# A change to a kernel

A Trainium2 kernel in raw Bass for eight cores. Each change is traced through the code before it is run; then its result is given, and at the end why.

## The inputs

From the reference program:

~~~python
D_MODEL = 1024
BATCH = 8
SEQ = 2048
DEPTH = 1
CTX_LEN = 256
GRID_W = 64
FOURIER_GROUPS = 4
FOURIER_GROUP_DIM = 128
FOURIER_WIDTH = FOURIER_GROUPS * FOURIER_GROUP_DIM
MLA_HEADS = 8
QK_NOPE_DIM = 64
QK_ROPE_DIM = 32
V_HEAD_DIM = 64
Q_LORA_RANK = 256
KV_LORA_RANK = 128
MIX_WIDTH = FOURIER_WIDTH + MLA_HEADS * V_HEAD_DIM
KV_COL = FOURIER_WIDTH + Q_LORA_RANK
IN_WIDTH = FOURIER_WIDTH + Q_LORA_RANK + KV_LORA_RANK + QK_ROPE_DIM
D_FF = -(-8 * D_MODEL // (3 * 256)) * 256
ROPE_BASE = 10000.0
NORM_EPS = 1e-6
Q_BLOCK = 128
def setup_inputs(seed: int = 0) -> dict:
    key = jax.random.key(seed)
    ks = jax.random.split(key, 20)
    f32 = jnp.float32
    def w(k, shape, fan_in):
        return jax.random.normal(k, shape, f32) * fan_in ** -0.5
    def gain(k, shape):
        return 1.0 + 0.1 * jax.random.normal(k, shape, f32)
    return {
        "x": jax.random.normal(ks[0], (BATCH, SEQ, D_MODEL), f32),
        "c": jax.random.normal(ks[1], (BATCH, D_MODEL), f32),
        "ctx": jax.random.normal(ks[2], (BATCH, CTX_LEN, D_MODEL), f32),
        "c_ctx": jax.random.normal(ks[3], (D_MODEL,), f32),
        "w_ada": w(ks[4], (DEPTH, D_MODEL, 6 * D_MODEL), D_MODEL),
        "b_ada": 0.02 * jax.random.normal(ks[5], (DEPTH, 6 * D_MODEL), f32),
        "g_pre_mix": gain(ks[6], (DEPTH, D_MODEL)),
        "g_post_mix": gain(ks[7], (DEPTH, D_MODEL)),
        "g_pre_ffn": gain(ks[8], (DEPTH, D_MODEL)),
        "g_post_ffn": gain(ks[9], (DEPTH, D_MODEL)),
        "w_in": w(ks[10], (DEPTH, D_MODEL, IN_WIDTH), D_MODEL),
        "g_q_a": gain(ks[11], (DEPTH, Q_LORA_RANK)),
        "w_q_b": w(ks[12], (DEPTH, Q_LORA_RANK, MLA_HEADS * (QK_NOPE_DIM + QK_ROPE_DIM)), Q_LORA_RANK),
        "g_kv_a": gain(ks[13], (DEPTH, KV_LORA_RANK)),
        "w_kv_b": w(ks[14], (DEPTH, KV_LORA_RANK, MLA_HEADS * (QK_NOPE_DIM + V_HEAD_DIM)), KV_LORA_RANK),
        "w_fourier": w(ks[15], (DEPTH, FOURIER_GROUPS, FOURIER_GROUP_DIM, FOURIER_GROUP_DIM), FOURIER_GROUP_DIM),
        "w_out": w(ks[16], (DEPTH, MIX_WIDTH, D_MODEL), MIX_WIDTH),
        "w_gate": w(ks[17], (DEPTH, D_MODEL, D_FF), D_MODEL),
        "w_up": w(ks[18], (DEPTH, D_MODEL, D_FF), D_MODEL),
        "w_down": w(ks[19], (DEPTH, D_FF, D_MODEL), D_FF),
    }
~~~

## The kernel

This version passes the check below. Parts that the changes do not touch are left out, as marked.

~~~python
from contextlib import ExitStack
import numpy as np
import ml_dtypes
import concourse.bass as bass
import concourse.mybir as mybir
from concourse.bass_utils import run_bass_kernel_spmd
F32 = mybir.dt.float32
BF16 = mybir.dt.bfloat16
AF = mybir.ActivationFunctionType
ALU = mybir.AluOpType
S = 2048
C = 256
D = 1024
NK = S + C
# ... lines 15 to 17 left out
SCALE = 96.0 ** -0.5
KB = 1024
# ... lines 20 to 28 left out
BLOCKS = [(hf, fb) for hf in range(2) for fb in range(6)]
def cols(fb):
    return 512 if fb < 5 else 256
# ... lines 32 to 39 stand in the diff
        q.append(("F", n))
        q += [("L", k + 2) for k in range(10) if last[k] == n]
        if n % 2 == 1:
            if t - 1 <= 15:
                q += [("X", t - 1), ("S", t - 1)]
# ... lines 45 to 51 stand in the diff
    q += [("Z", t) for t in range(8)]
    for n in range(44, 88):
        q.append(("F", n))
# ... lines 55 to 63 left out
def front():
    def queries(p):
        return [("br", p, gr, v) for gr in range(2) for v in range(2)] + [("bq", p, pr) for pr in range(4)]
# ... lines 67 to 77 stand in the diff
        for b, main in enumerate([("q", p, 0), ("q", p, 1), ("kv", p), ("kr", p), ("u", p, 0), ("u", p, 1), ("u", p, 2), ("u", p, 3)]):
            ev.append(main)
            if b == 0:
                ev += [("S", nt // 2), ("X", nt + 2)]
            if b == 1:
                ev += [("X", nt + 3), ("R", nt // 2 + 1)]
            if b == 3:
                ev += [("nq", p), ("S", nt // 2 + 1)]
            if b == 4:
                ev += [("Nq", p), ("nk", p)]
            if b == 5:
                ev.append(("Nk", p))
            if 2 <= b <= 5 and nt + b - 2 < TILE0[p + 2]:
                ev.append(("t", nt + b - 2))
            if b == 6:
                ev.append(("X", nt + 4))
            if b == 7:
                ev += [("X", nt + 5), ("R", nt // 2 + 2)]
# ... lines 96 to 101 left out
    ev += [("kv", 3), ("S", 8)] + todo[:2] + [("t", 14), ("kr", 3)] + todo[2:4] + [("t", 15), ("nk", 3)] + todo[4:6] + [("t", 16)] + todo[6:8]
    ev += [("Nk", 3), ("t", 17)] + todo[8:]
    todo = keys(3)
    ev += [("q", 4, 0)] + todo[:2] + [("q", 4, 1)] + todo[2:4] + [("kv", 4)] + todo[4:] + [("kr", 4), ("nq", 4), ("u", 4, 0), ("Nq", 4), ("nk", 4)]
    todo = keys(4) + queries(4)
    ev += [("u", 4, 1), ("Nk", 4), ("u", 4, 2)] + todo[:2] + [("u", 4, 3)] + todo[2:]
# ... lines 108 to 118 stand in the diff
        return nc.dram_tensor(name, list(shape), dt, kind="ExternalInput").ap()
    x_d = din("x", [S, D])
    ctx_d = din("ctx", [C, D])
# ... lines 122 to 129 left out
    win_d = din("w_in", [D, 960])
    wqb_d = din("w_q_b", [256, 1024])
    wkv_d = din("w_kv", [128, 1024])
    wf_d = din("w_f", [128, 512])
    wout_d = din("w_out", [D, D])
# ... lines 135 to 157 left out
    win = T("win", [128, 8, 960], BF16, R1 + 20 * KB)
# ... lines 159 to 171 left out
    wp = T("wp", [128, 8, 960], BF16, R6)
    wqb = T("wqb", [128, 2, 1024], BF16, R6 + 15 * KB)
    wkv = T("wkv", [128, 1024], BF16, R6 + 20 * KB)
# ... lines 175 to 194 left out
    p8x, p8o = p7x[0:2], p7x[2:4]
# ... lines 196 to 204 left out
    wout = T("wout", [128, 8, 1024], BF16, R6)
    PT = [T("PT%d" % i, [128, 1024], BF16, R7 + i * 2 * KB) for i in range(3)]
    G1 = T("G1", [128, 1024], F32, R8)
    G2 = T("G2", [128, 1024], F32, R8 + 4 * KB)
    o = R8 + 8 * KB
    wf = T("wf", [128, 4, 128], BF16, o); o += 1024
# ... lines 211 to 218 left out
    Acol = T("Acol", [128, 3, 8], F32, o); o += 96
    gqc = T("gqc", [128, 2], F32, o); o += 32
    gkvc = T("gkvc", [128, 1], F32, o); o += 32
# ... lines 222 to 225 left out
    rstd2 = T("rstd2", [128, 4], F32, o); o += 32
# ... lines 227 to 234 left out
    def pb(b, n=512, p0=0, p1=128):
        return psum[p0:p1, b, 0:n]
# ... lines 237 to 239 left out
        return psum[:, b:b + n, :].rearrange("p a b -> p (a b)").bitcast(BF16).rearrange("p (k t) -> p k t", k=8)
    tpx = [tpv(0, 1), tpv(1, 1)]
    tp7 = tpv(4, 2)
# ... lines 243 to 253 stand in the diff
            before["kv", g] = ("kv", g - 1)
    for g, old in ((1, 0), (2, 1), (4, 2)):
        before["q", g, 0], before["q", g, 1] = ("q", old, 0), ("q", old, 1)
# ... lines 257 to 268 left out
    def ntok(g):
        return C if g == CTX else 512
# ... lines 271 to 273 left out
        g = block_of(i)
        j = i - TILE0[g]
        return xT[g % 2][:, :, j * 128:(j + 1) * 128]
# ... lines 277 to 284 stand in the diff
    l_gate = [sem("l_gate%d" % i) for i in range(2)]
    l_tab, l_alt = sem("l_tab"), sem("l_alt")
    l_p7x = [sem("l_p7x%d" % i) for i in range(4)]
    l_x1 = [sem("l_x1_%d" % i) for i in range(2)]
    l_wg = [sem("l_wg%d" % i) for i in range(2)]
    l_p8x = [sem("l_p8x%d" % i) for i in range(2)]
# ... lines 291 to 297 stand in the diff
    p_kv, a_kvsq, p_kvn, a_kvln, a_kvrs, v_kvn = [sem(n) for n in ("p_kv", "a_kvsq", "p_kvn", "a_kvln", "a_kvrs", "v_kvn")]
    p_kr, v_kr, g_kr = [sem(n) for n in ("p_kr", "v_kr", "g_kr")]
    p_br, v_br, g_rq, p_bq, a_bq, v_bq = [sem(n) for n in ("p_br", "v_br", "g_rq", "p_bq", "a_bq", "v_bq")]
    p_bk, a_bk, v_bk, p_bv, a_bv, v_bv, g_vones = [sem(n) for n in ("p_bk", "a_bk", "v_bk", "p_bv", "a_bv", "v_bv", "g_vones")]
    p_s, a_exp, p_pv, v_den, v_cat = [sem(n) for n in ("p_s", "a_exp", "p_pv", "v_den", "v_cat")]
    v_eo, v_fold, v_end, v_prow, p_ch, v_pq, p_ea, v_ea, p_eb, v_four, p_wfo, v_wfo = [
        sem(n) for n in ("v_eo", "v_fold", "v_end", "v_prow", "p_ch", "v_pq", "p_ea", "v_ea", "p_eb", "v_four", "p_wfo", "v_wfo")]
    p_y, v_yc, v_ysq, a_ysq, g_yms, g_yrs, v_yt, g_x1, v_x1sq, a_x1sq, g_x1ms, g_x1rs, v_x1s, p_tp7, a_h2, v_h2 = [
        sem(n) for n in ("p_y", "v_yc", "v_ysq", "a_ysq", "g_yms", "g_yrs", "v_yt", "g_x1", "v_x1sq", "a_x1sq", "g_x1ms", "g_x1rs", "v_x1s", "p_tp7", "a_h2", "v_h2")]
    p_g, p_up, a_sg, v_act = [sem(n) for n in ("p_g", "p_up", "a_sg", "v_act")]
    p_z, a_zsq, g_zms, g_zrs, v_zt, g_zo, v_zo = [sem(n) for n in ("p_z", "a_zsq", "g_zms", "g_zrs", "v_zt", "g_zo", "v_zo")]
    def pe(e):
        def ada_cols(i, w, nns, b=7):
            cv = psum[:, b, 0:16].rearrange("p (n r) -> p n r", r=2)
            for nn in nns:
                for kc in range(8):
                    m = e.matmul(cv[:, nn, :], lhsT=w[:, kc, nn * 128:(nn + 1) * 128], rhs=sil_bf[:, kc, :], start=kc == 0, stop=kc == 7)
            if nn == 7:
                m.then_inc(p_ada, 1)
        def bias():
            for ch in range(8):
                c0 = ch * 128 if ch < 7 else 832
                for kc in range(8):
                    m = e.matmul(psum[:, bank["C", 0], 16 + ch * 2:18 + ch * 2], lhsT=win[:, kc, c0:c0 + 128], rhs=shb[:, kc, :], start=kc == 0, stop=kc == 7)
            m.then_inc(p_bias, 1)
        def freed(key):
            if key not in before:
                return
            old = before[key]
# ... lines 327 to 334 stand in the diff
                e.wait_ge(a_kvln, g + 1)
            elif kind == "q":
                e.wait_ge(v_qn, 2 * LAT[g] + old[2] + 1)
            elif kind == "kv":
                e.wait_ge(v_kvn, g + 1)
            elif kind == "kr":
                e.wait_ge(v_kr, g + 1)
            elif kind == "u":
                e.wait_ge(v_u if old[2] % 2 else a_u, 2 * LAT[g] + old[2] // 2 + 1)
            elif kind == "br":
                e.wait_ge(v_br, 4 * LAT[g] + 2 * old[2] + old[3] + 1)
            elif kind == "bq":
                e.wait_ge(a_bq, 4 * LAT[g] + old[2] + 1)
                e.wait_ge(v_bq, 4 * LAT[g] + old[2] + 1)
            elif kind == "bk":
                e.wait_ge(a_bk, 4 * g + old[2] + 1)
                e.wait_ge(v_bk, 4 * g + old[2] + 1)
            elif kind == "bv":
                e.wait_ge(v_bv if old[2] % 2 else a_bv, VEVEN[g] + old[2] // 2 + 1)
        def project(key, c0, done):
            g = key[1]
            b, t = bank[key], ntok(g)
            w, c0 = (wpc, c0 - 768) if g == CTX else (wp, c0)
            freed(key)
# ... lines 359 to 364 stand in the diff
        for ev in FRONT_PE:
            kind = ev[0]
            if kind == "t":
                i = ev[1]
# ... lines 369 to 374 stand in the diff
            elif kind == "A":
                e.wait_ge(c_sil, 1)
                e.wait_ge(l_sc, 16)
                ada_cols(0, wsc, range(8), bank[ev])
            elif kind == "C":
                e.wait_ge(l_sh, 16)
                freed(ev)
                ada_cols(1, wsh, range(8), bank[ev])
                e.wait_ge(v_shb, 1)
# ... lines 384 to 389 left out
            elif kind == "kv":
                if ev[1] == CTX:
                    e.wait_ge(a_t, 7)
                    e.wait_ge(v_t, 7)
                    e.wait_ge(g_wpc, 8)
                project(ev, 768, p_kv)
            elif kind == "kr":
# ... lines 397 to 399 left out
            elif kind == "nq":
# ... lines 401 to 404 left out
                for c in range(2):
                    m = e.matmul(pb(bank[ev]), lhsT=ones_bf[:], rhs=sq[:, c, :], start=c == 0, stop=c == 1)
                m.then_inc(p_qn, 1)
            elif kind == "nk":
# ... lines 409 to 411 left out
                e.matmul(pb(bank[ev], ntok(g)), lhsT=ones_bf[:], rhs=sk[:, 0:ntok(g)], start=True, stop=True).then_inc(p_kvn, 1)
            elif kind == "br":
# ... lines 414 to 420 stand in the diff
                m.then_inc(p_br, 1)
            elif kind == "bq":
                e.wait_ge(v_qn, 2 * LAT[ev[1]] + 2)
                freed(ev)
                for rc in range(2):
                    m = e.matmul(pb(bank[ev]), lhsT=wqb[:, rc, ev[2] * 128:(ev[2] + 1) * 128], rhs=qn[:, rc, :], start=rc == 0, stop=rc == 1)
                m.then_inc(p_bq, 1)
# ... lines 428 to 434 stand in the diff
                freed(ev)
                e.matmul(pb(bank[ev]), lhsT=kvn[:, ev[2] * 128:(ev[2] + 1) * 128], rhs=wkv[:, 512:1024], start=True, stop=True).then_inc(p_bv, 1)
        def scores(i):
            h, tq = UNITS[i // 9]
            sb = (i % 2) * 2
            if i == 0:
# ... lines 441 to 444 left out
                e.wait_ge(l_kr, 64)
            if i == 1:
                e.wait_ge(v_qn, 8)
            if i == 6:
                e.wait_ge(a_bk, 20)
                e.wait_ge(v_bk, 20)
                e.wait_ge(l_kr, 80)
            if i % 72 == 0:
                e.wait_ge(a_bq, 4 * (tq + 1))
                e.wait_ge(v_bq, 4 * (tq + 1))
                e.wait_ge(l_rq, 64 * (tq + 1))
# ... lines 456 to 461 left out
        def channels(ci):
# ... lines 463 to 469 left out
            for g in range(4):
                if ci < 16:
                    if ci == 0 and g == 0:
                        e.wait_ge(l_csc, 16)
# ... lines 474 to 510 left out
        def fold_wf(i):
            g, nh = i // 2, i % 2
# ... lines 513 to 519 left out
        def ada_between(i):
# ... lines 521 to 526 left out
            for n, at in GATE_AT.items():
                if at <= i < at + 8:
                    nh = (i - at) // 4
# ... lines 530 to 539 left out
        def y_between(i):
            for t, at in Y_AT.items():
                if at <= i < at + 8:
                    nh, c0 = (i - at) // 4, 2 * ((i - at) % 4)
# ... lines 544 to 594 left out
        for kind, n in SEQ:
# ... lines 596 to 634 left out
            elif kind == "Z":
# ... lines 636 to 640 left out
                if n >= 2:
                    e.wait_ge(v_zt, n - 1)
# ... lines 643 to 648 left out
    def act(e):
# ... lines 650 to 654 left out
        e.wait_ge(l_cvec, 16)
        e.activation(out=sil_bf[:], in_=csil[:], func=AF.Silu).then_inc(c_sil, 1)
        e.wait_ge(c_ones, 1)
        for ev in FRONT:
# ... lines 659 to 678 left out
            elif kind == "q":
                g, c = LAT[ev[1]], ev[2]
                e.wait_ge(p_q, 2 * g + c + 1)
                if g == 0:
                    e.wait_ge(v_bias, 1)
                elif c == 0:
                    e.wait_ge(v_qn, 2 * g)
                e.activation(out=sq[:, c, :], in_=pb(bank[ev]), func=AF.Square, bias=biasc[:, 4 + c, 0:1]).then_inc(a_qsq, 1)
            elif kind == "nq":
                g = LAT[ev[1]]
                e.wait_ge(p_qn, g + 1)
                e.activation(out=rbq[:], in_=pb(bank[ev]), func=AF.Ln, scale=1.0 / 256, bias=epst[:]).then_inc(a_qln, 1)
                e.wait_ge(a_qln, g + 1)
                e.activation(out=rbq[:], in_=rbq[:], func=AF.Exp, scale=-0.5).then_inc(a_qrs, 1)
            elif kind == "kv":
# ... lines 694 to 698 left out
                e.activation(out=sk[:, 0:t], in_=pb(bank[ev], t), func=AF.Square, bias=biasc[:, 6, r:r + 1]).then_inc(a_kvsq, 1)
            elif kind == "nk":
                g, t = ev[1], ntok(ev[1])
                e.wait_ge(p_kvn, g + 1)
                e.activation(out=rbk[:, 0:t], in_=pb(bank[ev], t), func=AF.Ln, scale=1.0 / 128, bias=epst[:]).then_inc(a_kvln, 1)
                e.wait_ge(a_kvln, g + 1)
                e.activation(out=rbk[:, 0:t], in_=rbk[:, 0:t], func=AF.Exp, scale=-0.5).then_inc(a_kvrs, 1)
# ... lines 706 to 711 stand in the diff
                e.wait_ge(p_bq, 4 * g + pr + 1)
                e.activation(out=QTl[g][0:64, 2 * pr, :], in_=pb(bank[ev], 512, 0, 64), func=AF.Copy).then_inc(a_bq, 1)
            elif kind == "bk":
                g, pr = ev[1:]
                e.wait_ge(p_bk, 4 * g + pr + 1)
                e.activation(out=kdst(g, 2 * pr + 1), in_=pb(bank[ev], ntok(g), 64, 128), func=AF.Copy).then_inc(a_bk, 1)
            elif kind == "bv" and ev[2] % 2 == 0:
                g, j = ev[1:]
                e.wait_ge(p_bv, TILE0[g] + j + 1)
                e.activation(out=Vt[:, vtile(g, j), :, 0:64], in_=pb(bank[ev]).rearrange("p (h d) -> p h d", h=8), func=AF.Copy).then_inc(a_bv, 1)
        done = {"y": 0, "X": 0}
        def ynorm(t):
# ... lines 724 to 727 left out
            if done["X"]:
                e.wait_ge(a_x1sq, done["X"])
# ... lines 730 to 734 left out
        def xnorm(t):
# ... lines 736 to 738 left out
            if done["X"]:
                e.wait_ge(a_x1sq, done["X"])
            e.wait_ge(g_x1rs, t - 3)
            done["X"] += 1
            e.activation(out=junk7[:], in_=p7x[c][:], func=AF.Square, scale=1.0 / 32, accum_out=ssq[:, c:c + 1]).then_inc(a_x1sq, 1)
        for i in range(NIT):
            e.wait_ge(p_s, i + 1)
            if i >= 3:
# ... lines 747 to 753 stand in the diff
            elif kind == "T" and n % 2:
                e.wait_ge(p_tp7, n + 1)
                for kc in range(4):
                    e.activation(out=h2T[:, kc, (n - 1) * 128:(n + 1) * 128], in_=tp7[:, kc, :], func=AF.Identity,
                                 scale=Acol[:, 2, kc:kc + 1], bias=modc[:, 3, kc, 0:1]).then_inc(a_h2, 1)
            elif kind == "F":
# ... lines 760 to 763 left out
            elif kind == "Z":
                q = (n % 2) * 2
                for nh in range(2):
                    e.wait_ge(p_z, 2 * n + nh + 1)
                    if n == 0 and nh == 0:
                        e.wait_ge(a_ysq, 10)
                        e.wait_ge(a_x1sq, 10)
                    if n or nh:
                        e.wait_ge(a_zsq, 2 * n + nh)
                    if n >= 2 and nh == 0:
                        e.wait_ge(g_zms, n - 1)
                    e.activation(out=junk7[:, 0:512], in_=pb(q + nh), func=AF.Square, scale=1.0 / 32, accum_out=ssq2[:, q + nh:q + nh + 1]).then_inc(a_zsq, 1)
    def dve(e):
        def cols_of(i, b=7):
# ... lines 778 to 780 left out
            e.wait_ge(l_small, 64)
            e.tensor_tensor(out=modc[:, j, :, 0], in0=cv[:, :, 0], in1=bcols[:, j * 8:(j + 1) * 8], op=ALU.add)
            e.tensor_tensor(out=modc[:, j, :, 1], in0=cv[:, :, 1], in1=bcols[:, j * 8:(j + 1) * 8], op=ALU.add).then_inc(v_ada, 1)
        e.memset(epst[:], EPS)
        e.memset(ones_bf[:], 1.0).then_inc(c_ones, 1)
        for ev in FRONT:
# ... lines 787 to 793 left out
            elif kind == "S":
# ... lines 795 to 798 left out
                e.tensor_scalar(out=xs(i)[:], in0=xst[i % 5][:], scalar1=rstd8[:, i % 8:i % 8 + 1], scalar2=None, op0=ALU.mult).then_inc(v_xs, 1)
            elif kind == "A":
                cols_of(0, bank[ev])
                e.wait_ge(v_ada, 1)
                for r in range(2):
                    e.scalar_tensor_tensor(out=Acol[:, r, :], in0=modc[:, 1, :, r], scalar=1.0, in1=gcols[:, 0, :], op0=ALU.add, op1=ALU.mult).then_inc(v_acol, 1)
# ... lines 805 to 811 stand in the diff
                e.tensor_copy(out=shb[:], in_=modc[:, 0, :, :]).then_inc(v_shb, 1)
# ... lines 813 to 824 stand in the diff
                if ev[1] != CTX:
                    g = LAT[ev[1]]
                    e.wait_ge(l_rope[g % 2], 16 * (g // 2 + 1))
                    if g:
                        e.wait_ge(g_kr, g)
                    e.scalar_tensor_tensor(out=kr1[96:128, :], in0=pb(b, 512, 64, 96), scalar=biasc[64:96, 7, 0:1], in1=ropet[g % 2][64:96, 0, :], op0=ALU.add, op1=ALU.mult)
                    e.scalar_tensor_tensor(out=kr2[96:128, :], in0=pb(b, 512, 96, 128), scalar=biasc[96:128, 7, 0:1], in1=ropet[g % 2][96:128, 1, :], op0=ALU.add, op1=ALU.mult).then_inc(v_kr, 1)
                else:
                    e.wait_ge(l_kr, 48)
                    e.tensor_scalar(out=krs[96:128, 0:C], in0=pb(b, C, 64, 96), scalar1=biasc[64:96, 7, 1:2], scalar2=None, op0=ALU.add).then_inc(v_kr, 1)
            elif kind == "Nq":
                g = LAT[ev[1]]
                e.wait_ge(a_qrs, g + 1)
                if g:
                    e.wait_ge(p_bq, 4 * g)
                for c in range(2):
                    e.scalar_tensor_tensor(out=qn[:, c, :], in0=pb(bank["q", ev[1], c]), scalar=biasc[:, 4 + c, 0:1], in1=rbq[:], op0=ALU.add, op1=ALU.mult).then_inc(v_qn, 1)
            elif kind == "Nk":
# ... lines 843 to 847 left out
                e.scalar_tensor_tensor(out=kvn[:, 0:t], in0=pb(bank["kv", g], t), scalar=biasc[:, 6, r:r + 1], in1=rbk[:, 0:t], op0=ALU.add, op1=ALU.mult).then_inc(v_kvn, 1)
            elif kind == "u" and ev[2] % 2:
                g, c = LAT[ev[1]], ev[2]
                e.wait_ge(p_u, 4 * g + c + 1)
                e.tensor_scalar(out=UT[:, c, g * 512:(g + 1) * 512], in0=pb(bank[ev]), scalar1=biasc[:, c, 0:1], scalar2=None, op0=ALU.add).then_inc(v_u, 1)
            elif kind == "br":
# ... lines 854 to 858 left out
                e.tensor_tensor(out=(rq2 if v else rq1)[:], in0=pb(bank[ev]), in1=ropet[g % 2][:, v, :], op=ALU.mult).then_inc(v_br, 1)
            elif kind == "bq":
                g, pr = LAT[ev[1]], ev[2]
                e.wait_ge(p_bq, 4 * g + pr + 1)
                e.tensor_copy(out=QTl[g][0:64, 2 * pr + 1, :], in_=pb(bank[ev], 512, 64, 128)).then_inc(v_bq, 1)
            elif kind == "bk":
                g, pr = ev[1:]
                e.wait_ge(p_bk, 4 * g + pr + 1)
                e.tensor_copy(out=kdst(g, 2 * pr), in_=pb(bank[ev], ntok(g), 0, 64)).then_inc(v_bk, 1)
            elif kind == "bv" and ev[2] % 2:
                g, j = ev[1:]
                e.wait_ge(p_bv, TILE0[g] + j + 1)
                e.tensor_copy(out=Vt[:, vtile(g, j), :, 0:64], in_=pb(bank[ev]).rearrange("p (h d) -> p h d", h=8)).then_inc(v_bv, 1)
        def fold_ends():
            e.wait_ge(a_u, 8)
# ... lines 874 to 878 left out
            e.tensor_tensor(out=u512[:], in0=UT[:, :, 512], in1=UT[:, :, 1536], op=ALU.add).then_inc(v_end, 1)
# ... lines 880 to 924 left out
        def inverse(u, part):
            sl = slice(part * 128, (part + 1) * 128)
# ... lines 927 to 955 left out
        def gate(n, nh):
            G = G1 if n == 4 else G2
            sl = slice(nh * 512, (nh + 1) * 512)
# ... lines 959 to 964 left out
        def yscale(t):
# ... lines 966 to 968 left out
            e.scalar_tensor_tensor(out=p7t[t % 2][:], in0=p7t[t % 2][:] if t < 6 else pb2(ybank(t)), scalar=rstd2[:, t % 4:t % 4 + 1], in1=G1[:], op0=ALU.mult, op1=ALU.mult).then_inc(v_yt, 1)
        def xscale(t):
# ... lines 971 to 973 left out
            e.tensor_scalar(out=p7xs[t % 4][:], in0=p7x[t % 4][:], scalar1=rstd[:, t % 4:t % 4 + 1], scalar2=None, op0=ALU.mult).then_inc(v_x1s, 1)
# ... lines 975 to 979 left out
        def ysquare(t):
# ... lines 981 to 986 left out
            e.scalar_tensor_tensor(out=junk7[:], in0=p7t[t % 2][:], scalar=1.0 / D, in1=p7t[t % 2][:], op0=ALU.mult, op1=ALU.mult, accum_out=ssq2[:, c:c + 1]).then_inc(v_ysq, 1)
        def xsquare(t):
# ... lines 989 to 993 left out
            e.scalar_tensor_tensor(out=junk7[:], in0=p7x[c][:], scalar=1.0 / D, in1=p7x[c][:], op0=ALU.mult, op1=ALU.mult, accum_out=ssq[:, c:c + 1]).then_inc(v_x1sq, 1)
# ... lines 995 to 1005 left out
        def ada_after(i):
            for n, at in ADA_AT.items():
                if i == at + 7:
                    cols_of(n)
                    if n == 2:
                        e.wait_ge(v_ada, 3)
                        e.scalar_tensor_tensor(out=Acol[:, 2, :], in0=modc[:, 4, :, 0], scalar=1.0, in1=gcols[:, 2, :], op0=ALU.add, op1=ALU.mult).then_inc(v_acol, 1)
            for n, at in GATE_AT.items():
                if i in (at + 3, at + 7):
                    gate(n, (i - at) // 4)
# ... lines 1016 to 1018 left out
        for i in range(NIT):
# ... lines 1020 to 1027 left out
            if i >= 11 and (i - 11) % 9 == 0 or i == NIT - 1:
                u = (i - 8) // 9
                quotient(u)
                if u == 0:
                    fold(2)
                    fold(3)
# ... lines 1034 to 1040 stand in the diff
            elif kind == "T" and n % 2:
                e.wait_ge(p_tp7, n + 1)
                for kc in range(4, 8):
                    e.tensor_scalar(out=h2T[:, kc, (n - 1) * 128:(n + 1) * 128], in0=tp7[:, kc, :], scalar1=Acol[:, 2, kc:kc + 1],
                                    scalar2=modc[:, 3, kc, 0:1], op0=ALU.mult, op1=ALU.add).then_inc(v_h2, 1)
            elif kind == "F":
# ... lines 1047 to 1049 left out
                e.wait_ge(p_up, n + 1)
                if n == 44:
                    e.wait_ge(p_z, 16)
# ... lines 1053 to 1059 stand in the diff
                    e.wait_ge(l_out[n % 2], 16 * (n // 2))
# ... lines 1061 to 1078 stand in the diff
        e.memset(mhalf[:], -0.5).then_inc(g_mhalf, 1)
        e.memset(Vt[:, 0:10, :, 64:128], 1.0).then_inc(g_vones, 1)
        nxs = 0
        for ev in FRONT:
            kind = ev[0]
            if kind == "S":
                i = 2 * ev[1]
                e.wait_ge(a_xrs, ev[1] + 1)
                e.tensor_scalar(out=xs(i)[:], in0=xst[i % 5][:], scalar1=rstd8[:, i % 8:i % 8 + 1], scalar2=1.0, op0=ALU.mult, op1=ALU.mult).then_inc(g_xs, 1)
                nxs = ev[1] + 1
            elif kind == "C":
                e.wait_ge(v_acol, 2)
# ... lines 1091 to 1096 stand in the diff
                e.wait_ge(v_wp, 8)
                e.memset(Vt[:, 10:18, :, 64:128], 1.0).then_inc(g_vones, 1)
            elif kind == "kr" and ev[1] != CTX:
                g = LAT[ev[1]]
                e.wait_ge(v_kr, ev[1] + 1)
                if g:
                    e.wait_ge(l_kr, 16 * ev[1])
                e.wait_ge(g_xs, nxs)
                e.wait_ge(g_wpc, 8)
# ... lines 1106 to 1108 left out
                e.tensor_tensor(out=krs[96:128, :], in0=kr1[96:128, :], in1=kr2[96:128, :], op=ALU.add).then_inc(g_kr, 1)
                e.wait_ge(g_kr, g + 1)
            elif kind == "br" and ev[3] == 1:
# ... lines 1112 to 1114 left out
                if g and gr == 0:
                    e.wait_ge(l_rq, 64 * g)
                e.tensor_tensor(out=Rq4[:, gr, :], in0=rq1[:], in1=rq2[:], op=ALU.add).then_inc(g_rq, 1)
        e.dma_start(out=csc[:], in_=csc_d).then_inc(l_csc, 16)
        e.wait_ge(p_t, 18)
# ... lines 1120 to 1132 stand in the diff
            e.dma_start(out=wst[k % 2][0][:, :, 0:n], in_=wgv[:, :, fb * 512:fb * 512 + n]).then_inc(l_wg[k % 2], 16)
            e.dma_start(out=wst[k % 2][1][:, :, 0:n], in_=wuv[:, :, fb * 512:fb * 512 + n]).then_inc(l_wg[k % 2], 16)
        def root(dst, ms, ms_done, ms_n, done):
            e.wait_ge(ms_done, ms_n)
            e.tensor_tensor(out=dst, in0=ms, in1=mhalf[:], op=ALU.pow).then_inc(done, 1)
        def yroot(t):
# ... lines 1139 to 1145 left out
            e.tensor_scalar(out=rstd2[:, c:c + 1], in0=ssq2[:, c:c + 1], scalar1=EPS, scalar2=1.0, op0=ALU.add, op1=ALU.mult).then_inc(g_yms, 1)
            root(rstd2[:, c:c + 1], rstd2[:, c:c + 1], g_yms, t + 1, g_yrs)
        def xroot(t):
# ... lines 1149 to 1155 left out
            e.tensor_scalar(out=rstd[:, c:c + 1], in0=ssq[:, c:c + 1], scalar1=EPS, scalar2=1.0, op0=ALU.add, op1=ALU.mult).then_inc(g_x1ms, 1)
            root(rstd[:, c:c + 1], rstd[:, c:c + 1], g_x1ms, t + 1, g_x1rs)
        def zroot(t):
            q = (t % 2) * 2
            e.wait_ge(a_zsq, 2 * t + 2)
            if t >= 2:
                e.wait_ge(v_zt, t - 1)
            e.tensor_scalar(out=ssq[:, q:q + 1], in0=ssq2[:, q:q + 1], scalar1=ssq2[:, q + 1:q + 2], scalar2=EPS, op0=ALU.add, op1=ALU.add).then_inc(g_zms, 1)
            root(rstd2[:, q:q + 1], ssq[:, q:q + 1], g_zms, t + 1, g_zrs)
        def residual(t):
            e.wait_ge(v_yt, t + 1)
            e.wait_ge(l_p7x[t % 4], 16 * (t // 4 + 1))
            e.tensor_tensor(out=p7x[t % 4][:], in0=p7x[t % 4][:], in1=p7t[t % 2][:], op=ALU.add).then_inc(g_x1, 1)
# ... lines 1169 to 1172 left out
            yroot(t)
            residual(t)
            xroot(t)
# ... lines 1176 to 1182 stand in the diff
                xroot(n)
            elif kind == "L":
                e.wait_ge(p_up, max(m for m, x in enumerate(SETS) if x[0] == n - 2) + 1)
                load_block(n)
            elif kind == "W":
                e.wait_ge(p_y, 16)
                if n < 3:
                    f0, f1 = ((0, 6), (6, 12), (12, 16))[n]
                    e.dma_start(out=wd0[:, f0:f1, :], in_=wdv[:, f0:f1, :]).then_inc(l_wdn, 16)
                else:
                    e.dma_start(out=wd1[:], in_=wdv[:, 16:22, :]).then_inc(l_wdn, 16)
            elif kind == "Z":
# ... lines 1195 to 1198 left out
                e.wait_ge(v_zt, n + 1)
                e.wait_ge(l_p8x[s], 16 * (n // 2 + 1))
                e.tensor_tensor(out=p8o[s][:], in0=p8o[s][:], in1=p8x[s][:], op=ALU.add).then_inc(g_zo, 1)
    def sp(e):
# ... lines 1203 to 1211 left out
        e.dma_start(out=csil[:], in_=cvecc_d).then_inc(l_cvec, 16)
        e.dma_start(out=ident[:], in_=ident_d).then_inc(l_ident, 16)
        for i in range(4):
            load_x(i)
        e.dma_start(out=gcols[:], in_=g4c_d).then_inc(l_small, 16)
        e.dma_start(out=bcols[:], in_=badac_d).then_inc(l_small, 16)
        e.dma_start(out=gqc[:], in_=gqc_d).then_inc(l_small, 16)
# ... lines 1219 to 1224 stand in the diff
        for ev in FRONT:
            kind = ev[0]
            if kind == "t" and 8 <= ev[1] + 5 < 18:
                load_x(ev[1] + 5)
            elif kind == "Nk":
# ... lines 1230 to 1235 left out
                e.dma_start(out=dst[64:96, :, :], in_=krs[96:128, 0:ntok(g)].unsqueeze(1).to_broadcast([32, 8, ntok(g)])).then_inc(l_kr, 16)
            elif kind == "bq" and ev[2] == 3:
                g = LAT[ev[1]]
                e.wait_ge(g_rq, 2 * g + 2)
                for hl in range(4):
                    e.dma_start(out=QTl[g][64:96, hl:8:4, :], in_=Rq4[hl * 32:(hl + 1) * 32, :, :]).then_inc(l_rq, 16)
                if g + 2 < 4:
                    load_rope(g + 2)
        for i, G, row in ((4, G1, 1), (5, G2, 3)):
            j = ADA[i]
            if i == 4:
                e.wait_ge(v_br, 16)
                e.wait_ge(v_kr, 5)
                e.wait_ge(p_bq, 16)
# ... lines 1250 to 1254 left out
            for nh in range(2):
                e.dma_start(out=tmpb[nh][:], in_=bada_d[j * 1024 + nh * 512:j * 1024 + (nh + 1) * 512].partition_broadcast(128)).then_inc(l_gate[i - 4], 16)
# ... lines 1257 to 1278 left out
        def load_p8(t):
# ... lines 1280 to 1282 left out
            e.dma_start(out=p8x[s][:], in_=x1_d[t * 128:(t + 1) * 128, :]).then_inc(l_p8x[s], 16)
        load_p8(0)
        load_p8(1)
        for t in range(15):
            e.wait_ge(g_zo, t + 1)
            e.dma_start(out=out_d[t * 128:(t + 1) * 128, :], in_=p8o[t % 2][:]).then_inc(l_out[t % 2], 16)
            if t + 2 < 16:
                load_p8(t + 2)
        for nh in range(2):
            e.wait_ge(v_zo, nh + 1)
            sl = slice(nh * 512, (nh + 1) * 512)
# ... lines 1294 to 1335 left out
def _prep(inp, b):
# ... lines 1337 to 1339 left out
    wqb = inp["w_q_b"][0]
# ... lines 1341 to 1345 left out
    wkv = np.concatenate([wkvb[:, :, :64].reshape(128, 512), wkvb[:, :, 64:].reshape(128, 512)], axis=1)
# ... lines 1347 to 1372 left out
~~~

## The check

Each version is built for the chip and then run in the instruction-level simulator with its race detector on. The run must end, and the outputs must be finite and agree with the reference within bounds. A version can fail by a data race, a semaphore race, a deadlock, NaN or inf, wrong values, a read of memory that it has not written, or a refusal by the build. The simulator fills memory that was never written with NaN and refuses most reads of bytes that still belong to an earlier tile.

## Change 1, to the kernel above

~~~diff
--- before.py
+++ after.py
@@ -32,8 +32,8 @@
 SETS = [(k, fi, tq) for k, (hf, fb) in enumerate(BLOCKS) for fi in range(cols(fb) // 128) for tq in range(2)]
 SETS = sorted(SETS[:16], key=lambda x: x[2]) + SETS[16:]
 def sequence():
-    q = [("y", 6), ("y", 7), ("T", 0), ("T", 1), ("T", 2), ("T", 3), ("S", 4), ("S", 5), ("X", 6), ("S", 6), ("F", 0), ("T", 4), ("X", 7), ("S", 7),
-         ("F", 1), ("T", 5), ("F", 2), ("T", 6), ("y", 8), ("F", 3), ("T", 7), ("F", 4)]
+    q = [("y", 6), ("y", 7), ("T", 0), ("T", 1), ("S", 4), ("T", 2), ("T", 3), ("S", 5), ("Y", 6), ("Y", 7), ("X", 6), ("S", 6), ("F", 0), ("T", 4),
+         ("X", 7), ("S", 7), ("F", 1), ("T", 5), ("F", 2), ("T", 6), ("y", 8), ("Y", 8), ("F", 3), ("T", 7), ("F", 4)]
     last = {k: max(n for n, x in enumerate(SETS) if x[0] == k) for k in range(12)}
     t = 9
     for n in range(5, 44):
@@ -45,7 +45,7 @@
             if 8 <= t - 2 <= 15:
                 q.append(("T", t - 2))
             if t < 16:
-                q.append(("y", t))
+                q += [("y", t), ("Y", t)]
             if t in (16, 18, 20, 22):
                 q.append(("W", (t - 16) // 2))
             t += 1
@@ -67,11 +67,11 @@
     def keys(p):
         return [("bk", p, pr) for pr in range(4)] + [("bv", p, j) for j in range(TILE0[p + 1] - TILE0[p])]
     ev = [("X", 0), ("X", 1), ("R", 0), ("S", 0), ("X", 2), ("X", 3), ("R", 1), ("S", 1)] + [("t", i) for i in range(4)] + [("A", 0)]
-    ev += [("q", 0, 0), ("q", 0, 1), ("kv", 0), ("C", 0), ("u", 0, 0), ("u", 0, 1), ("kr", 0), ("nq", 0), ("u", 0, 2), ("Nq", 0), ("nk", 0),
-           ("u", 0, 3), ("Nk", 0), ("W", 0), ("X", 4), ("X", 5), ("R", 2)]
+    ev += [("C", 0), ("u", 0, 0), ("kr", 0), ("q", 0, 0), ("q", 0, 1), ("u", 0, 1), ("kv", 0), ("u", 0, 2), ("W", 0), ("nq", 0), ("u", 0, 3),
+           ("Nq", 0), ("nk", 0), ("Nk", 0)]
     b = queries(0)
-    ev += b[:2] + [("S", 2)] + b[2:4] + [("X", 6), ("X", 7), ("R", 3)] + b[4:5] + [("t", 4)] + b[5:6] + [("S", 3), ("t", 5)] + b[6:]
-    ev += [("X", 8), ("X", 9), ("R", 4), ("t", 6), ("t", 7)]
+    ev += b[:2] + [("X", 4)] + b[2:4] + [("X", 5), ("R", 2)] + b[4:5] + [("S", 2), ("X", 6)] + b[5:6] + [("X", 7), ("R", 3)] + b[6:7]
+    ev += [("S", 3), ("t", 4)] + b[7:] + [("t", 5), ("X", 8), ("X", 9), ("R", 4), ("t", 6), ("t", 7)]
     todo = keys(0)
     for p in (1, 2):
         nt = TILE0[p + 1]
@@ -108,11 +108,12 @@
     return ev
 FRONT = front()
 def front_pe():
-    ev = [x for x in FRONT if x[0] != "C"]
-    at = ev.index(("u", 0, 1)) + 1
-    return ev[:at] + [("C", 0)] + ev[at:]
+    first = [("q", 0, 0), ("q", 0, 1), ("kv", 0), ("kr", 0), ("u", 0, 0), ("u", 0, 1), ("u", 0, 2), ("C", 0), ("u", 0, 3)]
+    ev = [x for x in FRONT if x not in first]
+    at = ev.index(("A", 0)) + 1
+    return ev[:at] + first + ev[at:]
 FRONT_PE = front_pe()
-FILLS = [e for e in FRONT_PE if e[0] in ("A", "C", "kr", "u", "nq", "nk", "br", "bq", "bk", "bv")]
+FILLS = [e for e in FRONT_PE if e[0] in ("A", "kr", "u", "nq", "nk", "br", "bq", "bk", "bv") and e != ("u", 0, 2)]
 def build():
     nc = bass.Bass("TRN2", target_bir_lowering=False)
     def din(name, shape, dt=F32):
@@ -243,11 +244,13 @@
     wada_v = wada_d.rearrange("(kc p) n -> p kc n", p=128)
     wgv = wg_d.rearrange("(kc p) n -> p kc n", p=128)
     wuv = wu_d.rearrange("(kc p) n -> p kc n", p=128)
+    winv = win_d.rearrange("(kc p) n -> p kc n", p=128)
     wdv = wd_d.rearrange("(fc p) n -> p fc n", p=128)
     def rotation(keys, n):
         return {k: (i % n, i // n + 1) for i, k in enumerate(keys)}
     bank = {key: 5 + i % 3 for i, key in enumerate(FILLS)}
     before = {key: FILLS[i - 3] for i, key in enumerate(FILLS) if i >= 3}
+    bank["u", 0, 2], bank["C", 0] = 0, 1
     for g in range(5):
         bank["q", g, 0], bank["q", g, 1], bank["kv", g] = 2, 3, 4
         if g:
@@ -277,8 +280,8 @@
     st = ExitStack()
     def sem(name):
         return st.enter_context(nc.semaphore(name))
-    l_cvec, l_ident, l_small, l_win, l_sc, l_sh, l_wq, l_csc, l_wout, l_wf, l_wdn, l_kr, l_rq = [
-        sem(n) for n in ("l_cvec", "l_ident", "l_small", "l_win", "l_sc", "l_sh", "l_wq", "l_csc", "l_wout", "l_wf", "l_wdn", "l_kr", "l_rq")]
+    l_cvec, l_ident, l_small, l_win, l_winu, l_sc, l_sh, l_wq, l_csc, l_wout, l_wf, l_wdn, l_kr, l_rq = [
+        sem(n) for n in ("l_cvec", "l_ident", "l_small", "l_win", "l_winu", "l_sc", "l_sh", "l_wq", "l_csc", "l_wout", "l_wf", "l_wdn", "l_kr", "l_rq")]
     l_x = [sem("l_x%d" % i) for i in range(5)]
     l_rope = [sem("l_rope%d" % i) for i in range(2)]
     l_wa = [sem("l_wa%d" % i) for i in range(2)]
@@ -291,7 +294,7 @@
     l_out = [sem("l_out%d" % i) for i in range(2)]
     c_ones, c_sil, v_rep, g_mhalf = sem("c_ones"), sem("c_sil"), sem("v_rep"), sem("g_mhalf")
     p_ada, v_ada, v_acol, p_gate, v_gsum, v_gate = [sem(n) for n in ("p_ada", "v_ada", "v_acol", "p_gate", "v_gsum", "v_gate")]
-    v_wp, g_wpc, v_shb, p_bias, v_bias, v_wq, v_wkv = [sem(n) for n in ("v_wp", "g_wpc", "v_shb", "p_bias", "v_bias", "v_wq", "v_wkv")]
+    v_wp, v_wpu, g_wpc, v_shb, p_bias, v_bias, g_wq, g_wkv = [sem(n) for n in ("v_wp", "v_wpu", "g_wpc", "v_shb", "p_bias", "v_bias", "g_wq", "g_wkv")]
     a_xsq, a_xln, a_xrs, g_xs, v_xs, p_t, a_t, v_t = [sem(n) for n in ("a_xsq", "a_xln", "a_xrs", "g_xs", "v_xs", "p_t", "a_t", "v_t")]
     p_u, a_u, v_u = sem("p_u"), sem("a_u"), sem("v_u")
     p_q, a_qsq, p_qn, a_qln, a_qrs, v_qn = [sem(n) for n in ("p_q", "a_qsq", "p_qn", "a_qln", "a_qrs", "v_qn")]
@@ -327,8 +330,6 @@
             kind, g = old[0], old[1]
             if kind == "A":
                 e.wait_ge(v_ada, 1)
-            elif kind == "C":
-                e.wait_ge(v_bias, 1)
             elif kind == "nq":
                 e.wait_ge(a_qln, LAT[g] + 1)
             elif kind == "nk":
@@ -359,6 +360,8 @@
             for kc in range(8):
                 if key == ("q", 0, 0):
                     e.wait_ge(v_wp, kc + 1)
+                if key == ("u", 0, 0):
+                    e.wait_ge(v_wpu, kc + 1)
                 m = e.matmul(pb(b, t), lhsT=w[:, kc, c0:c0 + 128], rhs=xT[g % 2][:, kc, 0:t], start=kc == 0, stop=kc == 7)
             m.then_inc(done, 1)
         e.wait_ge(l_ident, 16)
@@ -369,6 +372,10 @@
                 e.wait_ge(v_xs if i % 2 else g_xs, i // 2 + 1)
                 if i >= 2:
                     e.wait_ge(v_t if i % 2 else a_t, i // 2)
+                if i == 4:
+                    e.wait_ge(a_u, 2)
+                if i == 5:
+                    e.wait_ge(v_bias, 1)
                 for kc in range(8):
                     m = e.transpose(out=tpx[i % 2][:, kc, :], in_=xs(i)[:, kc * 128:(kc + 1) * 128], identity=ident[:])
                 m.then_inc(p_t, 1)
@@ -414,7 +421,7 @@
                 gr, v = ev[2:]
                 b = bank[ev]
                 e.wait_ge(v_qn, 2 * LAT[ev[1]] + 2)
-                e.wait_ge(v_wq, 2)
+                e.wait_ge(g_wq, 2)
                 freed(ev)
                 for rc in range(2):
                     m = e.matmul(pb(b), lhsT=wqb[:, rc, 512 + v * 256 + gr * 128:640 + v * 256 + gr * 128], rhs=qn[:, rc, :], start=rc == 0, stop=rc == 1)
@@ -428,7 +435,7 @@
             elif kind == "bk":
                 g, t = ev[1], ntok(ev[1])
                 e.wait_ge(v_kvn, g + 1)
-                e.wait_ge(v_wkv, 1)
+                e.wait_ge(g_wkv, 1)
                 freed(ev)
                 e.matmul(pb(bank[ev], t), lhsT=wkv[:, ev[2] * 128:(ev[2] + 1) * 128], rhs=kvn[:, 0:t], start=True, stop=True).then_inc(p_bk, 1)
             elif kind == "bv":
@@ -706,6 +713,8 @@
             elif kind == "u" and ev[2] % 2 == 0:
                 g, c = LAT[ev[1]], ev[2]
                 e.wait_ge(p_u, 4 * g + c + 1)
+                if g == 0 and c == 0:
+                    e.wait_ge(v_bias, 1)
                 e.activation(out=UT[:, c, g * 512:(g + 1) * 512], in_=pb(bank[ev]), func=AF.Identity, bias=biasc[:, c, 0:1]).then_inc(a_u, 1)
             elif kind == "bq":
                 g, pr = LAT[ev[1]], ev[2]
@@ -747,7 +756,7 @@
                 e.wait_ge(p_pv, i - 2)
             e.activation(out=PT[i % 3][:], in_=pb2((i % 2) * 2), func=AF.Exp).then_inc(a_exp, 1)
         for kind, n in SEQ:
-            if kind == "y":
+            if kind == "Y":
                 ynorm(n)
             elif kind == "X":
                 xnorm(n)
@@ -805,7 +814,10 @@
                 e.wait_ge(v_acol, 2)
                 e.wait_ge(l_win, 16)
                 for kc in range(8):
-                    e.tensor_scalar(out=wp[:, kc, :], in0=win[:, kc, :], scalar1=Acol[:, 0, kc:kc + 1], scalar2=None, op0=ALU.mult).then_inc(v_wp, 1)
+                    e.tensor_scalar(out=wp[:, kc, 512:960], in0=win[:, kc, 512:960], scalar1=Acol[:, 0, kc:kc + 1], scalar2=None, op0=ALU.mult).then_inc(v_wp, 1)
+                e.wait_ge(l_winu, 16)
+                for kc in range(8):
+                    e.tensor_scalar(out=wp[:, kc, 0:512], in0=win[:, kc, 0:512], scalar1=Acol[:, 0, kc:kc + 1], scalar2=None, op0=ALU.mult).then_inc(v_wpu, 1)
             elif kind == "C":
                 cols_of(1, bank[ev])
                 e.wait_ge(v_ada, 2)
@@ -813,12 +825,6 @@
                 e.wait_ge(p_bias, 1)
                 e.tensor_copy(out=biasc[:], in_=psum[:, bank[ev], 16:32].rearrange("p (n r) -> p n r", r=2)).then_inc(v_bias, 1)
                 e.wait_ge(v_bias, 1)
-            elif kind == "W":
-                e.wait_ge(l_wq, 32)
-                e.wait_ge(l_small, 64)
-                for rc in range(2):
-                    e.tensor_scalar(out=wqb[:, rc, :], in0=wqb[:, rc, :], scalar1=gqc[:, rc:rc + 1], scalar2=SCALE, op0=ALU.mult, op1=ALU.mult).then_inc(v_wq, 1)
-                e.tensor_scalar(out=wkv[:], in0=wkv[:], scalar1=gkvc[:, 0:1], scalar2=None, op0=ALU.mult).then_inc(v_wkv, 1)
             elif kind == "kr":
                 b = bank[ev]
                 e.wait_ge(p_kr, ev[1] + 1)
@@ -1034,7 +1040,7 @@
                     place_ends()
                     replicate()
         for kind, n in SEQ:
-            if kind == "y":
+            if kind == "Y":
                 yscale(n)
             elif kind == "S":
                 xscale(n)
@@ -1053,7 +1059,8 @@
                 e.tensor_tensor(out=act_of(fc)[:, tq * 512:(tq + 1) * 512], in0=sg[n % 2][:], in1=pb(7), op=ALU.mult).then_inc(v_act, 1)
             elif kind == "Z":
                 q = (n % 2) * 2
-                e.wait_ge(g_zrs, n + 1)
+                if n < 15:
+                    e.wait_ge(g_zrs, n + 1)
                 if n < 2:
                     e.wait_ge(l_x1[n % 2], 128)
                 else:
@@ -1061,18 +1068,23 @@
                 if n < 15:
                     e.scalar_tensor_tensor(out=p8o[n % 2][:], in0=pb2(q), scalar=rstd2[:, q:q + 1], in1=G2[:], op0=ALU.mult, op1=ALU.mult).then_inc(v_zt, 1)
                 else:
-                    e.wait_ge(l_p8x[1], 128)
                     for nh in range(2):
                         sl = slice(nh * 512, (nh + 1) * 512)
-                        e.scalar_tensor_tensor(out=p8o[1][:, sl], in0=pb(q + nh), scalar=rstd2[:, q:q + 1], in1=G2[:, sl], op0=ALU.mult, op1=ALU.mult).then_inc(v_zt, 1)
-                        e.wait_ge(v_zt, 16 + nh)
-                        e.tensor_tensor(out=p8o[1][:, sl], in0=p8o[1][:, sl], in1=p8x[1][:, sl], op=ALU.add).then_inc(v_zo, 1)
+                        e.wait_ge(a_zsq, 2 * n + nh + 1)
+                        e.tensor_tensor(out=p8o[1][:, sl], in0=G2[:, sl], in1=pb(q + nh), op=ALU.mult).then_inc(v_zt, 1)
+                    e.wait_ge(l_p8x[1], 128)
+                    e.wait_ge(v_zt, 17)
+                    e.wait_ge(g_zrs, n + 1)
+                    for nh in range(2):
+                        sl = slice(nh * 512, (nh + 1) * 512)
+                        e.scalar_tensor_tensor(out=p8o[1][:, sl], in0=p8o[1][:, sl], scalar=rstd2[:, q:q + 1], in1=p8x[1][:, sl], op0=ALU.mult, op1=ALU.add).then_inc(v_zo, 1)
     def pool(e):
         def load_ada(i, w, done):
             j = ADA[i]
             e.dma_start(out=w[:], in_=wada_v[:, :, j * 1024:(j + 1) * 1024]).then_inc(done, 16)
         load_ada(0, wsc, l_sc)
-        e.dma_start(out=win[:], in_=win_d.rearrange("(kc p) n -> p kc n", p=128)).then_inc(l_win, 16)
+        e.dma_start(out=win[:, :, 512:960], in_=winv[:, :, 512:960]).then_inc(l_win, 16)
+        e.dma_start(out=win[:, :, 0:512], in_=winv[:, :, 0:512]).then_inc(l_winu, 16)
         load_ada(1, wsh, l_sh)
         e.dma_start(out=wqb[:], in_=wqb_d.rearrange("(c p) n -> p c n", p=128)).then_inc(l_wq, 16)
         e.dma_start(out=wkv[:], in_=wkv_d).then_inc(l_wq, 16)
@@ -1091,6 +1103,12 @@
                 e.wait_ge(l_win, 16)
                 for kc in range(8):
                     e.tensor_scalar(out=wpc[:, kc, :], in0=win[:, kc, 768:960], scalar1=Acol[:, 1, kc:kc + 1], scalar2=None, op0=ALU.mult).then_inc(g_wpc, 1)
+            elif kind == "W":
+                e.wait_ge(l_wq, 32)
+                e.wait_ge(l_small, 64)
+                for rc in range(2):
+                    e.tensor_scalar(out=wqb[:, rc, :], in0=wqb[:, rc, :], scalar1=gqc[:, rc:rc + 1], scalar2=SCALE, op0=ALU.mult, op1=ALU.mult).then_inc(g_wq, 1)
+                e.tensor_scalar(out=wkv[:], in0=wkv[:], scalar1=gkvc[:, 0:1], scalar2=1.0, op0=ALU.mult, op1=ALU.mult).then_inc(g_wkv, 1)
             elif kind == "nk" and ev[1] == 0:
                 e.wait_ge(p_bias, 1)
                 e.wait_ge(g_wpc, 8)
@@ -1120,13 +1138,13 @@
         load_ada(2, wring[0], l_wa[0])
         e.wait_ge(p_u, 16)
         load_ada(3, wring[1], l_wa[1])
-        e.wait_ge(p_bq, 16)
-        e.dma_start(out=wout[:], in_=wout_d.rearrange("(kc p) n -> p kc n", p=128)).then_inc(l_wout, 16)
-        e.dma_start(out=wf[:], in_=wf_d.rearrange("d (g m) -> d g m", g=4)).then_inc(l_wf, 16)
         e.wait_ge(p_ada, 3)
         load_ada(4, wring[0], l_wa[0])
         e.wait_ge(p_ada, 4)
         load_ada(5, wring[1], l_wa[1])
+        e.wait_ge(p_bq, 16)
+        e.dma_start(out=wout[:], in_=wout_d.rearrange("(kc p) n -> p kc n", p=128)).then_inc(l_wout, 16)
+        e.dma_start(out=wf[:], in_=wf_d.rearrange("d (g m) -> d g m", g=4)).then_inc(l_wf, 16)
         def load_block(k):
             fb = BLOCKS[k][1]
             n = cols(fb)
@@ -1176,7 +1194,7 @@
         e.wait_ge(p_pv, NIT)
         load_block(1)
         for kind, n in SEQ:
-            if kind == "y":
+            if kind == "Y":
                 yroot(n)
                 residual(n)
             elif kind == "X":
@@ -1219,6 +1237,7 @@
         e.dma_start(out=gkvc[:], in_=gkvc_d).then_inc(l_small, 16)
         e.wait_ge(l_sh, 16)
         load_rope(0)
+        e.wait_ge(l_wq, 32)
         for i in range(4, 8):
             load_x(i)
         load_rope(1)
~~~

### Trace

1. The diff in order.
- `sequence`: new "Y" events; "y" stays as the PE event; `("S", 4)` moves between the T's.
- `front`: block 0 is reordered, "C" now leads, and X/S/R/t 4 to 9 move.
- `front_pe`/`FILLS`: a fixed list `first`; "C" and `("u",0,2)` leave the rotation of banks 5 to 7.
- `bank`: `("u",0,2)` gets bank 0 and `("C",0)` bank 1.
- Semaphores: `l_winu`, `v_wpu`, `g_wq`, `g_wkv` are new; `v_wq`, `v_wkv` go.
- PE: waits on `v_wpu`, on `a_u` 2 and `v_bias` for tiles 4 and 5, and on `g_wq`, `g_wkv`; the "C" branch of `freed` goes.
- ACT: `v_bias` wait at the first u; "Y".
- DVE: `wp` is scaled in two column ranges; "W" moves to Pool; last Z split.
- Pool: two `win` loads, "W", later `wout`/`wf` loads.
- SP: a wait on `l_wq` 32.

2. PE order after A0 is q0, q1, kv, kr, u0, u1, u2, C, u3, then nq, nk. Are the banks safe? `FILLS` starts A=5, kr=6, u0=7, u1=5, u3=6, nq=7, nk=5, first br=6. u1 waits `v_ada` 1, u3 waits `v_kr` 1, nq waits `a_u` 1, nk waits `v_u` 1, and the first br waits `v_u` 3//2+1 = 2. Each count names the evacuation of the bank's old owner. No rotation entry has C as `old`, so the removed branch is unneeded.

3. Banks 0 and 1 are also `tpx[0]` and `tpx[1]`. u2 writes bank 0 after tile 2, C writes bank 1 after tile 3. Both come after q0, whose matmuls read all of `xT[0]`; its own wait on the evacuations is in omitted lines. That product already needs tiles 0 to 3 evacuated, so the same completion covers the banks. Going back, tile 4 needs `a_u` 2: even u's count only on `a_u`, u0 gives 1 and u2 gives 2, and ACT's next u comes later. Tile 5 needs `v_bias` 1, incremented by the copy that reads bank 1 last; DVE's `cols_of(1)` read precedes it. Closed by those two waits.

4. Does the new front order cycle? DVE runs A (`v_wp` 8, then `v_wpu` 8), then C, which needs `p_ada` 2. PE reaches C through q0 (`v_wp`), u0 (`v_wpu`) and u1 (`v_ada` 1), all produced in DVE's A. C then needs `v_shb`, returned by DVE at once, and gives `p_bias`. u3 needs `v_kr` 1, which DVE makes after C from a kr product already issued. ACT's u0 waits `v_bias`, already on the way. `ropet[0]` is loaded after `l_sh`, an unconditional load. No cycle.

5. Who writes the columns read? q, kv and kr use columns 512 to 959 of `wp`, counted by `v_wp`; u uses 0 to 511, counted per `kc` by `v_wpu`. DVE waits `l_win` for the first and `l_winu` for the second. `bias` on PE reads all of `win`, after u0 observed `v_wpu` 8, hence after both loads. Pool's `wpc` reads 768 to 959, inside the `l_win` half.

6. Pool's `Vt` memset at nk waits `v_wp` 8, which now covers only half of DVE's reads of `win`. If `Vt` overlays `win`, is the other half ordered? The same branch has `e.wait_ge(p_bias, 1)`. `p_bias` follows u0 on PE, and u0 waited `v_wpu` 8; matmuls complete in program order, as the Trainium skill's TensorE page states. So DVE's reads are finished. Closed, indirectly.

7. "W" on Pool: its operands are SBUF tensors with pointer scalars, no PSUM. It brings `l_wq` 32 and `l_small` 64 (four loads of 16). `g_wq` reaches 2, `g_wkv` 1. br and bk wait for them; bq follows br and bv follows bk on PE. Pool reaches W after C and kr0, neither of which needs br. DVE uses neither weight otherwise.

8. X/S order in block 0: X4, X5, R2, S2, X6, X7, R3, S3, t4, t5. S3 now precedes t4. The opening already does S0 and S1 before t0, so four tiles fit in `xs`. SP issues x 4 to 7 before its loop, and x 9 at t4, after S2. Statistics use `i % 8`, so X8 comes after S0. Nothing waits backwards.

9. Shifted rotation: 102 fills become 100, so the last bq moves from bank 7 to 5. The waits before attention reuses 5 to 7 are left out. ACT's exps follow all its front work, but DVE's side cannot be settled from printed lines.

10. `wout` and `wf` now follow `p_ada` 4. If `fold_wf` came on PE before the third and fourth ada products, PE would stall forever. Its schedule and `ADA_AT` are left out; printed lines give no such order. `wring[0]` reload still waits `p_ada` 3, and the `wout` region still waits `p_bq` 16, after the last reads of `wp` and `wqb`.

11. "Y": PE issues y6, y7, T0 to T3 as before. ACT and DVE now drain T1 and T3 before Y6 and Y7. T2 needs T1's evacuation, which no longer stands behind Y. S4 replaces slot 0 after T0, S5 slot 1 after T1. Pool does Y6, Y7, X6 in that order, so S6 on DVE has its root after Y6. In the loop y and Y are adjacent, as before. y8 on PE comes after Y6 and Y7 on all engines. No cycle appears.

12. Last Z, n=15, q=2. DVE waits `a_zsq` 31, reads bank 2 while ACT squares bank 3, then waits 32 and reads bank 3. No shared bank at once. `p8o[1]` is guarded by `l_out[1]` 16*7 = 112. `v_zt` goes 15, 16, 17; the wait of 17 covers both products. `zroot(15)` needs `a_zsq` 32 and `v_zt` 14, both met, so `g_zrs` 16 arrives. Then (G2·z)·rstd + x1 is the same value; one PSUM input only. Eight loads make `l_p8x[1]` 128, and `v_zo` 1 and 2 release the stores.

13. No fault follows from the printed lines. The riskiest access is u2 and C borrowing the transpose banks, closed by `e.wait_ge(a_u, 2)` and `e.wait_ge(v_bias, 1)`; next is the `Vt` memset, closed by `p_bias`. Residual risk sits in the unseen schedule around `wf` and the shifted banks. The forecast is a pass.

Verdict before the run: it passes the check (chance of passing: 80 in 100).

### Result

The version passed the check. It also gave the right result on a Trainium2 chip.

## Why change 1 passed

A near version read memory that it had not written, or went out of bounds:

~~~text
RuntimeError: Attempt to read data for sbuf tensor biasc_158 (id: 121) accessed memory that's uninitialized
~~~

From that version to this one:

~~~diff
--- before.py
+++ after.py
@@ -714,4 +714,6 @@
                 g, c = LAT[ev[1]], ev[2]
                 e.wait_ge(p_u, 4 * g + c + 1)
+                if g == 0 and c == 0:
+                    e.wait_ge(v_bias, 1)
                 e.activation(out=UT[:, c, g * 512:(g + 1) * 512], in_=pb(bank[ev]), func=AF.Identity, bias=biasc[:, c, 0:1]).then_inc(a_u, 1)
             elif kind == "bq":
~~~

The easiest place to break is ACT's first read of `biasc`. In `front`, `("u", 0, 0)` now stands before `("q", 0, 0)`. ACT's Identity activation for `u` reads `bias=biasc[:, c, 0:1]`, while the other early reader, `q`, carries its own `e.wait_ge(v_bias, 1)` for `g == 0`.

In the kernel before the change `q` came first on ACT, so its wait also covered the later `u`. That order is gone.

`e.wait_ge(p_u, 4 * g + c + 1)` cannot stand in for it. PE runs `u0` as the fifth entry of `first` and `C` as the eighth, so `p_u` reaches 1 before the bias matmuls raise `p_bias`, and only after those does DVE's `tensor_copy` fill `biasc` and raise `v_bias`.

The added lines `if g == 0 and c == 0:` and `e.wait_ge(v_bias, 1)` close the gap. The near version lacks just these two, and its message names the sbuf tensor `biasc_158` as uninitialized. The message does not name the reading instruction, but the printed code leaves only one: every other printed read of `biasc` comes after a `v_bias` wait on its own engine (the `g == 0` wait of `q` on ACT, or the wait that ends `C` on DVE), so in the near version only ACT's activation for `u0` is unguarded. Later ACT reads of `biasc` follow this wait in program order.

The rule comes from the code: `v_bias` marks `biasc` as written, and `p_u` 1 does not.

The trace in hindsight. The forecast was right, but the step nearest the real risk, step 4, treats ACT's `v_bias` wait only as a possible cycle ("already on the way"). It never asks whether `p_u` 1 already implies a filled `biasc`, which it does not. Step 13 names the borrowed banks 0 and 1 as the riskiest access instead.

Recounted and right: 102 fills against 100, last `bq` from bank 7 to 5, `v_zt` 15 to 17, `l_p8x[1]` 128. Steps 3, 9 and 10 rested partly on left-out lines. The pass settles the doubts of steps 9 and 10 in the simulator: no race on the shifted banks and no stall at `wf` were found there.

To carry over. When events are reordered in a per-engine list, look for a wait that an earlier event made for a later one on the same engine; the event that now comes first must have it, in itself or ahead of it on that engine, unless a wait or barrier already ahead of it there proves the guarded write complete.
